# A change to a kernel

A Trainium2 kernel in raw Bass. Each change is traced through the code before it is run; then its result is given, and at the end why.

## The inputs

From the reference program:

~~~python
D_MODEL = 1024
BATCH = 1
SEQ = 256
DEPTH = 1
DEC_BATCH = 1
DEC_SEQ = 64
PAST_LEN = 512
CHUNK = 64
EPS = 1e-6
D_S5 = 512
S5_GROUP = 16
S5_GROUPS = D_S5 // S5_GROUP
S5_STATE = 64
ML_HEADS = 4
ML_HEAD_DIM = 128
D_ML = ML_HEADS * ML_HEAD_DIM
N_EXPERTS = 32
TOP_K = 4
D_FF = 1024
SWIGLU_LIMIT = 7.0
SWIGLU_ALPHA = 1.702
MOE_BLOCK = 128
D_IN = D_S5 + 4 * D_ML + 2 * ML_HEADS + 2 * D_MODEL
kernel_name = 'hybrid_s5_mlstm_moe_stream_step'
~~~

The reference program's inputs, by name, type and shape:

~~~text
x_prompt: float32 [1, 256, 1024]
x_sample: float32 [1, 64, 1024]
state_s5_re: float32 [1, 1, 32, 64]
state_s5_im: float32 [1, 1, 32, 64]
state_ml_C: float32 [1, 1, 4, 128, 128]
state_ml_n: float32 [1, 1, 4, 128]
state_ml_m: float32 [1, 1, 4]
norm_mix: float32 [1, 1024]
w_in: float32 [1, 1024, 4616]
b_ig: float32 [1, 4]
b_fg: float32 [1, 4]
s5_a_re: float32 [1, 32, 64]
s5_a_im: float32 [1, 32, 64]
s5_log_dt: float32 [1, 32]
s5_b_re: float32 [1, 32, 64, 16]
s5_b_im: float32 [1, 32, 64, 16]
s5_c_re: float32 [1, 32, 16, 64]
s5_c_im: float32 [1, 32, 16, 64]
s5_d: float32 [1, 512]
w_s5_glu: float32 [1, 512, 2048]
ml_gn: float32 [1, 512]
w_ml_out: float32 [1, 512, 1024]
w_out: float32 [1, 1024, 1024]
norm_moe: float32 [1, 1024]
w_router: float32 [1, 1024, 32]
b_router: float32 [1, 32]
w_gate_up: float32 [1, 32, 1024, 2048]
b_gate_up: float32 [1, 32, 2048]
w_down: float32 [1, 32, 1024, 1024]
b_down: float32 [1, 32, 1024]
norm_final: float32 [1024]
~~~

## The kernel

This version passes the check below. Parts that the changes do not touch are left out, as marked.

~~~python
from contextlib import ExitStack
import numpy as np
import concourse.bass as bass
from concourse import mybir
P = 128
ALU = mybir.AluOpType
ACT = mybir.ActivationFunctionType
AX_X = mybir.AxisListType.X
F32 = mybir.dt.float32
BF16 = mybir.dt.bfloat16
I32 = mybir.dt.int32
U32 = mybir.dt.uint32
D = 1024
DK = D // P
TP, TS = 256, 64
T = TP + TS
TILES = [(0, 128), (128, 128), (256, 64)]
# ... lines 18 to 21 left out
NJ = S5G * S5P // P
H, HD = 4, 128
NE, TOPK, FF = 32, 4, 1024
FK = FF // P
SLOT = 64
MAXB = -(-T // SLOT)
# ... lines 28 to 38 left out
C_ID, C_TRI, C_ONE, C_SLOT, C_EXP = 0, 128, 256, 384, 512
C_KEEP = 544
# ... lines 41 to 44 left out
CHUNK = 2048
WIDE = 2 * CHUNK
# ... lines 47 to 74 left out
def hybrid_stream_step(nc, a, out):
    with ExitStack() as ctx:
# ... lines 77 to 79 left out
        def S(name):
            if name not in sems:
                sems[name] = ctx.enter_context(nc.semaphore(name))
            return sems[name]
        class Order:
            def __init__(self, eng, name):
                self.eng, self.sem, self.count = eng, S(name), 0
            def start(self, ins):
                self.count += 1
                ins.then_inc(self.sem, 1)
            def wait(self):
                self.eng.wait_ge(self.sem, self.count)
            def __call__(self, ins):
                self.start(ins)
                self.wait()
        FIRST = CHUNKS * WIDE
        big = sb("big", [P, FIRST + 3 * DK * T + 4 * T])
        ring, after = big[:, 0:FIRST], big[:, FIRST:]
        m2 = sb("m2", [P, 12288])
        acc = sb("acc", [P, 3, D])
        uT = sb("uT", [P, 4, T])
        bgu3 = sb("bgu3", [P, 2 * FF], BF16)
        cst = sb("cst", [P, C_KEEP])
        vc = sb("vc", [P, 16])
        st = sb("st", [P, 24])
# ... lines 105 to 107 left out
        cum = sb("cum", [1, NE + 1], I32)
        cumf = sb("cumf", [1, 4, NE + 1])
        psum = ctx.enter_context(nc.psum_tensor("psum", [P, 8, 512], F32))
        PJ = [psum[:, 0], psum[:, 1], psum[:, 4], psum[:, 5]]
        GB, UB, DB, HB, XB, PTB, CB = 0, 1, 2, 3, 4, 5, 6
        XT = (2, 6, 4)
        LB, RB = (5, 2, 7), (3, 6, 2)
        LAST = (CB, GB, DB)
        ident = cst[:, C_ID:C_ID + P]
        ones = cst[:, C_ONE:C_ONE + P]
        def flat(t):
            n = len(t.shape)
            if n == 2:
                return t[:, :]
            names = " ".join("abcde"[:n - 1])
            return t.rearrange(f"p {names} -> p ({names})")
        def cut(ap, *dims):
            names = "abcde"[:len(dims)]
            return ap.rearrange(f"p ({' '.join(names)}) -> p {' '.join(names)}", **dict(zip(names, dims)))
# ... lines 127 to 151 left out
        wg = r.take(DK, 32)
# ... lines 153 to 155 left out
        bnat, bpad = w.take(2, NJ, S5C), w.take(2, NJ, 32)
# ... lines 157 to 194 left out
        osb = w.take(512)
# ... lines 196 to 198 left out
        pt = w.take(T)
# ... lines 200 to 205 left out
        square2 = cut(m2[:, 0:3 * D], 3, D)
        bd3 = cut(w.take(D // 2).bitcast(BF16), 1, D)[0:3 * NE, 0]
        nfb = nmb
# ... lines 209 to 247 left out
        for g in range(4):
            groups.append([(4, 0, w_glu[:, :, 256 * g:256 * g + 256]),
                           (4, 256, w_glu[:, :, D + 256 * g:D + 256 * g + 256])])
# ... lines 251 to 310 left out
                row = 4 * (c - GU_CHUNKS) * P
                src = a["w_down"][0, bass.ds(e, 1), row:row + 4 * P, :].rearrange("a (p k) n -> p (a k n)", k=4)
            eng.dma_start(dst, src).then_inc(S(f"w_landed{k}"), 16)
        @block.sync
# ... lines 315 to 325 stand in the diff
                    dst = cut(wr[:, g % 3], kk, CHUNK // kk)[:, :, c0:c0 + src.shape[2]]
                    sp.dma_start(dst, src).then_inc(S(f"slot_landed{g % 3}"), 16)
                if g == 0:
                    for n, x in ((A_RE, a["s5_a_re"][0]), (A_IM, a["s5_a_im"][0]), (H0R, a["state_s5_re"][0, 0]), (H0I, a["state_s5_im"][0, 0])):
# ... lines 330 to 336 stand in the diff
                    for k, x in enumerate((a["s5_c_re"][0], a["s5_c_im"][0])):
                        sp.dma_start(cnat[:, k], x.rearrange("g c s -> (g c) s").rearrange("(q r) s -> r q s", r=P)).then_inc(S("cnat_landed"), 16)
                    sp.dma_start(c0n, a["state_ml_C"][0, 0].rearrange("h v k -> v h k")).then_inc(S("c0_landed"), 16)
                    sp.dma_start(n0n, a["state_ml_n"][0, 0]).then_inc(S("c0_landed"), 16)
                    sp.dma_start(wg[:, :, 0:H], w_in[:, :, GATE0:GATE0 + H]).then_inc(S("wg_landed"), 16)
                    sp.dma_start(wg[:, :, H:2 * H], w_in[:, :, GATE0 + H:GATE0 + 2 * H]).then_inc(S("wg_landed"), 16)
# ... lines 343 to 346 left out
                    sp.dma_start(flat(prm[0:4, NRM + 1:NRM + 3, :]), a["norm_moe"][0].rearrange("(c q) -> c q", q=2 * P)).then_inc(S("nm_landed"), 16)
# ... lines 348 to 356 left out
                if g == 23:
                    sp.wait_ge(S("hT_read"), NC)
                    sp.wait_ge(S("cn_ready"), NC)
# ... lines 360 to 366 stand in the diff
                if g == 23:
                    sp.wait_ge(S("pj_done"), T_ML)
                    sp.dma_start(wrt, a["w_router"][0].rearrange("(k p) e -> p k e", p=P)).then_inc(S("wrt_landed"), 16)
# ... lines 370 to 383 left out
            def load_expert(turn_, r, peeled=False):
                e = turn_ * TURN + r
                if r != 1 or not peeled:
                    before = sp.value_load(cum[0:1, bass.ds(e - 1, 1)], min_val=0, max_val=NE * MAXB)
# ... lines 388 to 390 left out
                before = sp.value_load(cum[0:1, bass.ds(e, 1)], min_val=1, max_val=NE * MAXB)
# ... lines 392 to 399 left out
            for i, (t0, n) in enumerate(TILES):
                sp.wait_ge(S("y_ready"), i + 1)
                sp.dma_start(y_rows[i], acc[0:n, i, :]).then_inc(S("y_stored"), 16)
            sp.wait_ge(S("y_stored"), 48)
        @block.tensor
        def _(pe):
            def turn(dst, src, n):
                return pe.transpose(dst, src, ident[0:n, 0:n])
            def head(h, n):
                c = C_HEAD - C_KEEP + h * P
# ... lines 410 to 414 left out
            def project(j, g, kk, rhs, col):
# ... lines 416 to 418 left out
                w = cut(wr[:, g % 3], kk, CHUNK // kk)
# ... lines 420 to 422 left out
            def project_v(j, chunks):
# ... lines 424 to 426 left out
                for n, c in enumerate(chunks):
                    for k in range(DK):
                        for hp in range(2):
                            w = cut(wr[:, (6 + hp) % 3], DK, CHUNK // DK)
                            mm = pe.matmul(bank(j)[half(hp), n * 2 * HD:(n + 1) * 2 * HD], xnT[:, k, c * CH:(c + 1) * CH], w[:, k, :],
                                           start=(k == 0), stop=(k == DK - 1), skip_group_check=True)
# ... lines 433 to 522 left out
            def natural(n):
# ... lines 524 to 528 left out
                for i, c in enumerate(range(2 * n, min(2 * n + 2, NC))):
                    for a_ in range(2):
                        for hp in range(2):
                            mm = pe.matmul(psum[half(hp), 6 + n % 2, (2 * i + a_) * HD:(2 * i + a_ + 1) * HD],
                                           kT[:, 2 * hp + a_, c * CH:(c + 1) * CH], ident, start=True, stop=True, skip_group_check=True)
                mm.then_inc(S("nat_done"), 1)
            def scores(a_):
                if a_ == 0:
                    pe.wait_ge(S("nat_read"), 3)
                for c in range(NC):
                    for hp in range(2):
                        mm = pe.matmul(psum[half(hp), 6 + a_, c * CH:(c + 1) * CH], kT[:, 2 * hp + a_, c * CH:(c + 1) * CH],
                                       qT[:, 2 * hp + a_, c * CH:(c + 1) * CH], start=True, stop=True, skip_group_check=True)
# ... lines 542 to 544 left out
            def chunk(c):
                if c > 0:
# ... lines 547 to 550 left out
                    for a_ in range(2):
                        for hp in range(2):
                            h = 2 * hp + a_
                            mm = pe.matmul(psum[half(hp), 4, cols(a_)], qT[:, h, c * CH:(c + 1) * CH], state[:, h, :],
                                           start=True, stop=True, skip_group_check=True)
# ... lines 556 to 561 left out
                for a_ in range(2):
                    for hp in range(2):
                        mm = pe.matmul(psum[:, 6 + hp, cols(a_)], kn[half(hp), c, a_, :], vw[half(hp), a_, :],
                                       start=True, stop=True, skip_group_check=True)
# ... lines 566 to 571 left out
                for a_ in range(2):
                    for hp in range(2):
                        mm = pe.matmul(psum[half(hp), 2 + hp, cols(a_)], wt[half(hp), a_, c, :], vn[half(hp), c, a_, :],
                                       start=True, stop=True, skip_group_check=True)
# ... lines 576 to 593 left out
                for n in range(4):
                    mm = turn(psum[0:NJ, 2, n * P:(n + 1) * P], fin[:, n, :], P)
                mm.then_inc(S("finT"), 1)
            steps = dict(s5_columns=s5_columns, gate_part=gate_part, gate_sum=gate_sum, state_in=state_in,
# ... lines 598 to 604 stand in the diff
                    mm = turn(psum[:, 2 + 2 * i + k // 4, (k % 4) * P:(k % 4) * P + n], xn[0:n, i, k * P:(k + 1) * P], n)
                mm.then_inc(S("xT"), 1)
# ... lines 607 to 612 stand in the diff
                if 12 <= j < 16:
                    project_v(j, ((0, 1), (2,), (3,), (4,))[j - 12])
                else:
                    project(j, j // 2, DK, xnT, (j % 2) * P)
# ... lines 617 to 645 left out
            wo = [wo0] + [cut(wr[:, g % 3], DK, 256) for g in range(G_OUT, G_OUT + 3)]
            def rows_out(i, gg):
                t0, n = TILES[i]
# ... lines 649 to 656 left out
                for k in range(DK):
                    for at in range(0, P, n):
                        c = at // n * w
                        mm = pe.matmul(PJ[j % 2][at:at + n, 0:w], gS[:, k, t0:t0 + n], wo[gg][:, k, c:c + w],
                                       start=(k == 0), stop=(k == DK - 1), skip_group_check=True)
                mm.then_inc(S("pj_done"), 1)
            def x1_turned(i, ks, b, rows_):
                n = TILES[i][1]
                pe.wait_ge(S("x1_ready"), rows_)
                for k in ks:
                    at = (k - ks[0]) * n
                    mm = turn(psum[:, b + at // 512, at % 512:at % 512 + n], acc[0:n, i, k * P:(k + 1) * P], n)
                mm.then_inc(S("xmT"), 1)
            def logits(i, ks):
                n = TILES[i][1]
                for k in ks:
                    mm = pe.matmul(psum[0:n, LB[i], 0:NE], xT[i][:, k, :], wrt[:, k, :],
                                   start=(k == 0), stop=(k == DK - 1), skip_group_check=True)
                return mm
            def rank(i, b):
                n, nb = TILES[i][1], TILES[b][1]
# ... lines 678 to 724 left out
            def combine(g, i):
                t0, n = TILES[i]
# ... lines 727 to 729 left out
                pe.wait_ge(S("added"), 6 * g + (2 * i + 2))
                pe.sem_inc(S("combine_go"), 1)
                for hf in range(2):
                    s64 = slice(SLOT * hf, SLOT * hf + SLOT)
                    mm = pe.matmul(psum[0:n, CB + hf, :], pt[s64, t0:t0 + n], osb[s64, :], start=True, stop=True)
                mm.then_inc(S("combined"), 1)
# ... lines 736 to 742 left out
            def expert(turn_, r):
                e = turn_ * TURN + r
                first = pe.value_load(cum[0:1, bass.ds(e, 1)], min_val=0, max_val=NE * MAXB)
                end = pe.value_load(cum[0:1, bass.ds(e + 1, 1)], min_val=1, max_val=NE * MAXB)
                with pe.Fori(first, end) as g:
                    pe.wait_ge(S("gu_read"), 2 * g + 2)
                    pe.wait_ge(S("xe_ready"), g + 1)
                    for c in range(GU_CHUNKS):
                        pe.wait_ge(S(f"w_landed{slot(r, c)}"), 16 * loads(turn_, r, c))
                        for k in range(2):
                            for gu in range(2):
                                for hf in range(2):
                                    base = slot(r, c) * WIDE + k * CHUNK + gu * FF + hf * 512
                                    mm = pe.matmul(psum[SLOT * hf:SLOT * hf + SLOT, GB + gu, :], xeT[:, GU_CHUNKS * k + c, :], big[:, base:base + 512],
                                                   start=(c + k == 0), stop=(c == GU_CHUNKS - 1 and k == 1), skip_group_check=True)
                                if c == GU_CHUNKS - 1 and k == 1 and gu == 0:
                                    mm.then_inc(S("gate_done"), 1)
                            if c == GU_CHUNKS - 1 and k == 0:
                                pe.wait_ge(S("csel_ready"), g + 1)
                                for gu in range(2):
                                    for hf in range(2):
                                        base = gu * FF + hf * 512
                                        pe.matmul(psum[SLOT * hf:SLOT * hf + SLOT, GB + gu, :], csel, bgu3[0:3 * NE, base:base + 512],
                                                  start=False, stop=False, skip_group_check=True)
# ... lines 767 to 770 left out
                    for i, (t0, n) in enumerate(TILES):
                        mm = turn(psum[:, PTB, t0:t0 + n], pw[0:n, i, :], n)
# ... lines 773 to 780 left out
                    for hf in range(2):
                        mm = pe.matmul(psum[SLOT * hf:SLOT * hf + SLOT, DB, :], csel, bd3[:, hf * 512:(hf + 1) * 512],
                                       start=True, stop=False, skip_group_check=True)
                    mm.then_inc(S("csel_used"), 1)
                    for c in range(DN_CHUNKS):
                        k_down = slot(r, GU_CHUNKS + c)
                        pe.wait_ge(S(f"w_landed{k_down}"), 16 * loads(turn_, r, GU_CHUNKS + c))
                        for m in range(4):
# ... lines 789 to 792 left out
                            for hf in range(2):
                                base = k_down * WIDE + m * D + hf * 512
                                mm = pe.matmul(psum[SLOT * hf:SLOT * hf + SLOT, DB, :], hT[:, m, c, :], big[:, base:base + 512],
                                               start=False, stop=(c == DN_CHUNKS - 1 and m == 3), skip_group_check=True)
# ... lines 797 to 799 left out
                    expert(turn_, r)
            blocks = pe.value_load(cum[0:1, NE:NE + 1], min_val=1, max_val=NE * MAXB)
            pe.wait_ge(S("osb_ready"), blocks + 1)
            pe.wait_ge(S("pt_ready"), blocks + 1)
# ... lines 804 to 813 stand in the diff
            def deviation(i, n, squares):
                act.wait_ge(S("ss"), squares)
                nc.scalar.activation(st[0:n, 6 + i:7 + i], st[0:n, i:i + 1], ACT.Sqrt, bias=st[0:n, 13:14], scale=1.0 / D).then_inc(S("rms"), 1)
            nc.scalar.preload_act_table(ACT.Sqrt)
            for i, (t0, n) in enumerate(TILES):
                act.wait_ge(S(f"x_landed{i}"), 16)
                nc.scalar.activation(xn[0:n, i, :], acc[0:n, i, :], ACT.Square, accum_out=st[0:n, i:i + 1]).then_inc(S("ss"), 1)
# ... lines 821 to 850 left out
            def sines(q):
# ... lines 852 to 855 left out
                sine(sn[:, js, TP:T], sn[:, js, 0:TS], ACT.Sin, scale=2 * PI_IN).then_inc(S("sines"), 1)
                act.wait_ge(S("sines"), 5 * q + 2)
                sine(ct[:, js, TP:T], ct[:, js, 0:TS], ACT.Sin, bias=quarter, scale=-2 * PI_IN).then_inc(S("sines"), 1)
# ... lines 859 to 861 left out
            def state_in(_):
                act.wait_ge(S("setup_turned"), SETUP_STATE)
                do(nc.scalar.copy(cn0[:, :, 0:HD], cut(psum[:, 6, :], H, HD)))
                nc.scalar.copy(cn0[:, :, HD], psum[:, 7, 0:H]).then_inc(S("setup_read"), 1)
            def c_matrix(_):
                act.wait_ge(S("setup_turned"), SETUP_C)
                do(nc.scalar.copy(flat(ctt[:, 0]), psum[:, 6, :]))
                nc.scalar.mul(flat(ctt[:, 1]), psum[:, 7, :], -1.0).then_inc(S("setup_read"), 1)
            def b_matrix(_):
                act.wait_ge(S("setup_turned"), SETUP_B)
                do(nc.scalar.copy(flat(btz[:, 0]), psum[:, 6, :]))
                do(nc.scalar.copy(flat(btz[64:128, 1]), psum[0:64, 7, :]))
                do(nc.scalar.copy(flat(btz[0:64, 1]), psum[64:128, 7, :]))
# ... lines 875 to 879 left out
            def row_columns(_):
# ... lines 881 to 883 left out
                nc.scalar.copy(flat(dec), psum[:, 5, DEC_AT:DEC_AT + H * NC]).then_inc(S("cols_ready"), 1)
# ... lines 885 to 887 left out
            def natural(n):
                act.wait_ge(S("nat_done"), n + 1)
                c1 = min(2 * n + 2, NC)
                nc.scalar.copy(kn[:, 2 * n:c1], cut(psum[:, 6 + n % 2, 0:(c1 - 2 * n) * 2 * HD], c1 - 2 * n, 2, HD)).then_inc(S("nat_read"), 1)
# ... lines 892 to 894 left out
            def states_out(s):
                act.wait_ge(S("co_done"), s + 1)
                nc.scalar.copy(flat(stage[s][0]), psum[:, 6, :]).then_inc(S("co_read"), 1)
# ... lines 898 to 917 left out
            for j in range(T_GLU):
# ... lines 919 to 927 left out
                elif j < 16:
                    c0, n = ((0, 2), (2, 1), (3, 1), (4, 1))[j - 12]
                    act.wait_ge(S("pj_done"), j + 1)
                    nc.scalar.copy(vn[:, c0:c0 + n, :, 0:HD], cut(bank(j)[:, 0:n * 2 * HD], n, 2, HD)).then_inc(S(f"pj_free{j % 2}"), 1)
# ... lines 932 to 977 left out
            for q in range(3):
                r32 = slice(q * NE, (q + 1) * NE)
                nc.scalar.copy(sel[r32], ident[r32, r32][:, :, None].to_broadcast([NE, NE, SLOT])).then_inc(S("sel_ready"), 1)
# ... lines 981 to 985 left out
            def root_table():
                do(nc.scalar.activation(st[0:1, 12:13], ones[0:1, 0:1], ACT.Sqrt))
            root_table()
            def normalised(i):
                n = TILES[i][1]
                act.wait_ge(S("inv_ready"), i + 1)
                x, inv = halves(acc[0:n, i, :]), st[0:n, 9 + i:10 + i]
                nc.scalar.activation(cut(parts[0:n, 0, i, :], 2, D // 2), x, ACT.Copy, scale=inv).then_inc(S("hi_ready"), 1)
                nc.scalar.activation(cut(xm[i][0:n, :], 2, D // 2), x, ACT.Copy, scale=inv).then_inc(S("xm_ready"), 1)
            for i in range(2):
                act.wait_ge(S("x1_ready"), 4 * i + 4)
                nc.scalar.activation(xm[i], acc[:, i, :], ACT.Square, accum_out=st[:, i:i + 1]).then_inc(S("ss"), 1)
# ... lines 998 to 1001 left out
            s64 = slice(0, TS)
            act.wait_ge(S("x1_ready"), 10)
            nc.scalar.activation(scr2[0][s64], acc[s64, 2, 0:512], ACT.Square, accum_out=st[s64, 2:3]).then_inc(S("ss"), 1)
            act.wait_ge(S("ss"), 6)
            do(nc.scalar.activation(st[s64, 14:15], st[s64, 2:3], ACT.Identity, bias=st[s64, 13:14], scale=1.0 / D))
            middle(1, P)
            act.wait_ge(S("x1_ready"), 11)
            nc.scalar.activation(scr2[1][s64, 0:256], acc[s64, 2, 512:768], ACT.Square, accum_out=st[s64, 15:16]).then_inc(S("ss"), 1)
            act.wait_ge(S("ss"), 7)
            do(nc.scalar.activation(st[s64, 16:17], st[s64, 15:16], ACT.Identity, bias=st[s64, 14:15], scale=1.0 / D))
            act.wait_ge(S("x1_ready"), 12)
            nc.scalar.activation(scr2[1][s64, 256:512], acc[s64, 2, 768:1024], ACT.Square, accum_out=st[s64, 17:18]).then_inc(S("ss"), 1)
            act.wait_ge(S("ss"), 8)
            nc.scalar.activation(st[s64, 8:9], st[s64, 17:18], ACT.Sqrt, bias=st[s64, 16:17], scale=1.0 / D).then_inc(S("rms"), 1)
            normalised(2)
            middle(2, TS)
            for i, (t0, n) in enumerate(TILES):
# ... lines 1019 to 1021 left out
                nc.scalar.activation(f8[:, 4:8], t8[:, 0:4], ACT.Exp, bias=f8[:, 8:9], accum_out=f8[:, 9:10]).then_inc(S("top_exp"), 1)
            act.wait_ge(S("cum_ready"), 1)
            nc.scalar.preload_act_table(ACT.Sigmoid)
            with act.Fori(0, NE) as e:
                first = act.value_load(cum[0:1, bass.ds(e, 1)], min_val=0, max_val=NE * MAXB)
                end = act.value_load(cum[0:1, bass.ds(e + 1, 1)], min_val=1, max_val=NE * MAXB)
                with act.Fori(first, end) as g:
                    act.wait_ge(S("gu_read"), 2 * g + 3)
                    nc.scalar.activation(sg, gm, ACT.Sigmoid, scale=ALPHA).then_inc(S("sg_ready"), 1)
                    act.wait_ge(S("turned"), 2 * g + 1)
                    nc.scalar.activation(flat(hT[:, 0:2]), psum[:, HB, 0:2 * P], ACT.Copy).then_inc(S("lo_ready"), 1)
                    act.wait_ge(S("chunks_used"), CHUNKS * g + 2 * CHUNKS)
                    act.wait_ge(S("combined"), 3 * g + 3)
# ... lines 1035 to 1049 stand in the diff
                for par in range(2):
                    c = C_PAR - C_KEEP + par
                    do(nc.gpsimd.tensor_scalar(cpad[:, k, :, par, :], cnat[:, k], cst2[:, c:c + 1], None, ALU.mult))
            pool.sem_inc(S("cpad_ready"), 1)
            pool.wait_ge(S("xnT_ready"), 3)
            nc.gpsimd.memset(vn[:, :, :, HD:HD + 1], 1.0).then_inc(S("vn_ones"), 1)
            def s5_in(j):
# ... lines 1057 to 1070 left out
                tt(hh[:, o, 1, :], hh[:, o, 1, :], ptmp[:, 1, :], ALU.add).then_inc(S("h_ready"), 1)
                pool.wait_ge(S("h_ready"), j + 1)
            def chunk(c):
# ... lines 1074 to 1080 left out
                nc.gpsimd.tensor_tensor(vw, vn[:, c], wcol[:, 1, c, :][:, :, None].to_broadcast([P, 2, HD + 1]),
# ... lines 1082 to 1093 left out
            for name, n in (("cur_set", 1), ("added", 2), ("gu_read", 2), ("lo_ready", 1), ("hi_copied", 1), ("gathered", 1),
# ... lines 1095 to 1097 left out
            do(nc.gpsimd.memset(pt, 0.0))
# ... lines 1099 to 1102 left out
            with pool.Fori(0, NE) as e:
                first = pool.value_load(cum[0:1, bass.ds(e, 1)], min_val=0, max_val=NE * MAXB)
                end = pool.value_load(cum[0:1, bass.ds(e + 1, 1)], min_val=1, max_val=NE * MAXB)
# ... lines 1106 to 1108 left out
                with pool.Fori(first, end) as g:
# ... lines 1110 to 1113 left out
                    for i in range(3):
                        ts(pb[:, i, :], cst[:, C_SLOT:C_SLOT + SLOT], cur[:, i:i + 1], None, ALU.is_equal).then_inc(S("pool_p"), 1)
# ... lines 1116 to 1128 left out
                    for i in range(3):
                        ts(pw[:, i, :], cst[:, C_SLOT:C_SLOT + P], cur[:, i:i + 1], cur[:, 3 + i:4 + i],
                           ALU.is_equal, ALU.mult).then_inc(S("pool_pw"), 1)
# ... lines 1132 to 1136 left out
        def _(dve):
            v = nc.vector
            do = Order(dve, "dve_order")
            def inverse_rms(i, n, k):
                dve.wait_ge(S("rms"), 3 * k + i + 1)
                do(v.reciprocal(st[0:n, 9 + i:10 + i], st[0:n, 6 + i:7 + i]))
                return st[0:n, 9 + i:10 + i]
            def scaled(i):
                n = TILES[i][1]
# ... lines 1146 to 1159 stand in the diff
                                ALU.mult).then_inc(S("xnT_ready"), 1)
            def q(k):
                return prm[:, k, :]
            dve.wait_ge(S("factors"), 1)
            dt = prm[:, LDT, 2:4][:, :, None].to_broadcast([NJ, 2, S5P])
            v.tensor_tensor(cut(q(X0), 2, S5P), cut(q(A_RE), 2, S5P), dt, ALU.mult).then_inc(S("angles"), 1)
            do(v.tensor_tensor(cut(q(DAI), 2, S5P), cut(q(A_IM), 2, S5P), dt, ALU.mult))
            do(v.tensor_scalar(q(X1), q(DAI), 1.0 / TWO_PI, ROUND, ALU.mult, ALU.add))
            do(v.tensor_scalar(q(X1), q(X1), ROUND, None, ALU.subtract))
            do(v.scalar_tensor_tensor(out=q(RED), in0=q(X1), scalar=-PI2_A, in1=q(DAI), op0=ALU.mult, op1=ALU.add))
            do(v.scalar_tensor_tensor(out=q(RED), in0=q(X1), scalar=-PI2_B, in1=q(RED), op0=ALU.mult, op1=ALU.add))
            do(v.scalar_tensor_tensor(out=q(RED), in0=q(X1), scalar=-PI2_C, in1=q(RED), op0=ALU.mult, op1=ALU.add))
# ... lines 1172 to 1174 left out
            do(v.tensor_scalar(q(X2), q(X2), TWO_PI / 4, None, ALU.add))
# ... lines 1176 to 1181 left out
            do(v.tensor_tensor(q(DEN), q(DEN), q(X2), ALU.add))
# ... lines 1183 to 1186 left out
            do(v.tensor_tensor(q(FR), q(FR), q(X2), ALU.add))
# ... lines 1188 to 1192 left out
            dve.sem_inc(S("prm_ready"), 1)
            def s5_columns(_):
                dve.wait_ge(S("prmT"), 1)
# ... lines 1196 to 1202 stand in the diff
                    do(v.tensor_tensor(btmp2[:, n], bnat[:, k], f, ALU.mult))
                for par in range(2):
                    s, c = slice(64 * par, 64 * par + 64), slice(S5C * par, S5C * par + S5C)
                    do(v.tensor_tensor(bpad[s, 0, :, c], btmp2[s, 0], btmp2[s, 1], ALU.subtract))
                    do(v.tensor_tensor(bpad[s, 1, :, c], btmp2[s, 2], btmp2[s, 3], ALU.add))
                dve.sem_inc(S("bpad_ready"), 1)
            def moe_norm(_):
                dve.wait_ge(S("nm_turned"), 1)
                v.tensor_copy(flat(nmc), psum[:, 2, 0:NJ]).then_inc(S("nmc_ready"), 1)
            def doubled(x, k, m):
                def span(b):
                    return x[:, :, b:b + m]
                by = x[:, :, m - 1:m].to_broadcast([P, x.shape[1], m])
                do(v.tensor_tensor(span(m), span(0), by, ALU.add))
                do(v.tensor_scalar(k, span(m), ROUND, ROUND, ALU.add, ALU.subtract))
# ... lines 1218 to 1232 left out
            def gate_scan(_):
# ... lines 1234 to 1236 left out
                seg = cst2[0:H, C_SEG - C_KEEP:C_SEG - C_KEEP + T]
                do(v.tensor_tensor_scan(R[R_B], seg, R[R_LF], 0.0, ALU.mult, ALU.add))
                do(v.tensor_tensor_scan(R[R_M][:, 0:TP], R[R_LF][:, 0:TP], R[R_IG][:, 0:TP], 0.0, ALU.add, ALU.max))
                do(v.tensor_tensor_scan(R[R_M][:, TP:T], R[R_LF][:, TP:T], R[R_IG][:, TP:T], bcol[0:H, 1:2], ALU.add, ALU.max))
# ... lines 1241 to 1244 left out
                do(v.tensor_tensor(wi[:, 1:NCP, :], al[:, 1:NCP, :], m[:, 0:NCP - 1, CH - 1:CH].to_broadcast([H, NCP - 1, CH]), ALU.add))
                do(v.tensor_scalar(wi[:, NCP, :], al[:, NCP, :], bcol[0:H, 1:2], None, ALU.add))
                do(v.tensor_tensor(by_chunk(R_WE), by_chunk(R_A), al[:, :, CH - 1:CH].to_broadcast([H, NC, CH]), ALU.add))
                dve.sem_inc(S("wexp"), 1)
            def decay_matrix(a_):
                dve.wait_ge(S("dm_done"), a_ + 1)
                mask = cst2[:, C_CAUSAL - C_KEEP:C_CAUSAL - C_KEEP + CH][:, None, :].to_broadcast([P, NC, CH])
                v.tensor_tensor(wt[:, a_], cut(psum[:, 6 + a_, 0:T], NC, CH), mask, ALU.add).then_inc(S("dm_read"), 1)
            def s5_in(j):
# ... lines 1254 to 1264 left out
                do.wait()
                do.start(v.tensor_tensor(zz[:, b, 0, :], zz[:, b, 0, :], dtmp[:, 0, :], ALU.add))
# ... lines 1267 to 1273 left out
                do.wait()
# ... lines 1275 to 1280 left out
            def weigh(a_):
                dve.wait_ge(S("sc_done"), a_ + 1)
                dve.wait_ge(S("wt_ready"), a_ + 1)
                v.tensor_tensor(flat(wt[:, a_]), psum[:, 6 + a_, 0:T], flat(wt[:, a_]), ALU.mult).then_inc(S("st_ready"), 1)
# ... lines 1285 to 1288 left out
            def chunk(c):
# ... lines 1290 to 1293 left out
                else:
# ... lines 1295 to 1299 left out
                    do.wait()
# ... lines 1301 to 1309 left out
                for hp in range(2):
                    r64 = slice(CH * hp, CH * hp + CH)
                    inner = cut(psum[r64, 2 + hp, 0:2 * (HD + 1)], 2, HD + 1)
                    if c == 0:
                        do.start(v.tensor_copy(num[r64], inner))
                    else:
                        do.start(v.tensor_tensor(num[r64], num[r64], inner, ALU.add))
                do.wait()
# ... lines 1318 to 1324 left out
                do(v.tensor_tensor(hn, num[:, :, 0:HD], d2[:, :, None].to_broadcast([P, 2, HD]), ALU.mult))
                for a_ in range(2):
                    do.start(v.bn_stats(bns[:, a_, :], hn[:, a_, :]))
                do.wait()
                for a_ in range(2):
                    do.start(v.bn_aggr(mv[:, a_, :], bns[:, a_, :]))
                do.wait()
                v.tensor_scalar(d2, mv[:, :, 1], EPS, None, ALU.add).then_inc(S("var_ready"), 1)
# ... lines 1333 to 1337 left out
                do.wait()
                dve.sem_inc(S("hn_ready"), 1)
            def turn(c):
# ... lines 1341 to 1346 left out
                do.wait()
# ... lines 1348 to 1367 left out
            for i in range(DK):
# ... lines 1369 to 1371 left out
                    v.tensor_tensor(bias, bias, bias3[i // 2 - 1], ALU.subtract).then_inc(S("bias_rest"), 1)
                dve.wait_ge(S("pj_done"), j + 1)
                if i > 1:
                    dve.wait_ge(S("mix_ready"), i - 1)
                v.tensor_tensor(gtmp[i % 2], bank(j)[:, 0:T], gM[:, i, :], ALU.mult).then_inc(S(f"pj_free{j % 2}"), 1)
                dve.wait_ge(S(f"pj_free{j % 2}"), j // 2 + 1)
                v.tensor_tensor(gS[:, i, :], gS[:, i, :], gtmp[i % 2], ALU.add).then_inc(S("mix_ready"), 1)
            dve.wait_ge(S("res_landed"), 48)
            def turned_rows(i, ks, b, done):
                n = TILES[i][1]
                dve.wait_ge(S("xmT"), done)
                if i == 1:
                    dve.wait_ge(S("logits"), 1)
                src = cut(flat(psum[:, b:b + 2, :])[:, 0:n * len(ks)], len(ks), n)
                v.tensor_copy(xT[i][:, ks[0]:ks[-1] + 1, :], src).then_inc(S("xT_ready"), 1)
            def residual(i, gg):
                n = TILES[i][1]
# ... lines 1389 to 1391 left out
                for at in range(0, P, n):
                    c = 256 * gg + at // n * w
                    x = acc[0:n, i, c:c + w]
                    do.start(v.tensor_tensor(x, x, PJ[j % 2][at:at + n, 0:w], ALU.add))
                do.wait()
                dve.sem_inc(S(f"pj_free{j % 2}"), 1)
                dve.sem_inc(S("x1_ready"), 1)
            def inverse(i):
                inverse_rms(i, TILES[i][1], 1)
                dve.sem_inc(S("inv_ready"), 1)
            def first_rest(i):
                n = TILES[i][1]
# ... lines 1404 to 1406 left out
            def last_rest(i):
                n = TILES[i][1]
                dve.wait_ge(S("mid_ready"), i + 1)
                v.tensor_tensor(parts[0:n, 2, i, :], xm[i][0:n, :], parts[0:n, 1, i, :], ALU.subtract).then_inc(S("parts_ready"), 1)
            exps = cst[:, C_EXP:C_EXP + NE]
            def of(i):
                n = TILES[i][1]
                return [n] + [x[0:n] for x in top[i]]
            def choose(i):
                n, lg, t8, i8, f8 = of(i)
                dve.wait_ge(S("logits"), i + 1)
                do(v.scalar_tensor_tensor(out=lg, in0=psum[0:n, LB[i], 0:NE], scalar=st[0:n, 9 + i:10 + i], in1=brt[0:n, :],
                                          op0=ALU.mult, op1=ALU.add))
# ... lines 1420 to 1423 left out
                for k in range(TOPK):
                    if k == 0:
                        do(v.tensor_scalar(m, exps[0:n, :], f8[:, 0:1], None, ALU.is_equal))
                    else:
                        do(v.scalar_tensor_tensor(out=m, in0=exps[0:n, :], scalar=f8[:, k:k + 1], in1=m, op0=ALU.is_equal, op1=ALU.add))
                dve.sem_inc(S("mask_ready"), 1)
                v.tensor_scalar(f8[:, 8:9], t8[:, 0:1], -1.0, None, ALU.mult).then_inc(S("top_ready"), 1)
            def rank_table(i):
                n = TILES[i][1]
                dve.wait_ge(S("ranks"), i + 1)
                do(v.scalar_tensor_tensor(out=tab[0:n, :, i], in0=psum[0:n, RB[i], 0:NE], scalar=1.0, in1=msk[0:n, i, :],
                                          op0=ALU.add, op1=ALU.mult))
# ... lines 1436 to 1476 left out
            for i in range(3):
                do.start(v.tensor_scalar(pb[:, i, :], cst[:, C_SLOT:C_SLOT + SLOT], tab[:, 0, i:i + 1], None, ALU.is_equal))
            do.wait()
# ... lines 1480 to 1482 left out
            do(v.tensor_scalar(cumf[:, 0, 1:], cnt, float(SLOT), 1.0, ALU.is_gt, ALU.add))
            for b in range(2, MAXB):
                do(v.scalar_tensor_tensor(out=cumf[:, (b - 1) % 2, 1:], in0=cnt, scalar=float(b * SLOT), in1=cumf[:, b % 2, 1:],
                                          op0=ALU.is_gt, op1=ALU.add))
            do(v.tensor_tensor_scan(cumf[:, 2, 1:], ones[0:1, 0:NE], cumf[:, (MAXB - 2) % 2, 1:], 0.0, ALU.mult, ALU.add))
            do(v.tensor_copy(cum[:, :], cumf[:, 2, :]))
            dve.sem_inc(S("cum_ready"), 1)
            def x_columns(g):
                dve.wait_ge(S("gathered"), g + 2)
                v.tensor_tensor(xeT, cut(psum[:, XB, :], DK, SLOT), nmc[:, 1, :][:, :, None].to_broadcast([P, DK, SLOT]),
                                ALU.mult).then_inc(S("xe_ready"), 1)
            def add(g, i):
                n = TILES[i][1]
                dve.wait_ge(S("combined"), 3 * g + (i + 1))
                for hf in range(2):
                    x = acc[0:n, i, hf * 512:(hf + 1) * 512]
                    v.tensor_tensor(x, x, psum[0:n, CB + hf, :], ALU.add).then_inc(S("added"), 1)
# ... lines 1500 to 1503 left out
            with dve.Fori(0, NE) as e:
                first = dve.value_load(cum[0:1, bass.ds(e, 1)], min_val=0, max_val=NE * MAXB)
                end = dve.value_load(cum[0:1, bass.ds(e + 1, 1)], min_val=1, max_val=NE * MAXB)
                with dve.Fori(first, end) as g:
                    for i in range(3):
                        add(g, i)
# ... lines 1510 to 1517 left out
                    v.scalar_tensor_tensor(out=flat(hm), in0=um, scalar=1.0, in1=sg, op0=ALU.add, op1=ALU.mult).then_inc(S("hm_ready"), 1)
                    dve.wait_ge(S("pt_done"), g + 2)
                    v.tensor_copy(pt, psum[:, PTB, 0:T]).then_inc(S("pt_ready"), 1)
# ... lines 1521 to 1541 stand in the diff
        "s5_c_re", "s5_c_im", "s5_d", "w_s5_glu", "ml_gn", "w_ml_out", "w_out", "norm_moe", "w_router",
        "b_router", "w_gate_up", "b_gate_up", "w_down", "b_down", "norm_final"]
_STATES = [(1, 1, S5G, S5P), (1, 1, S5G, S5P), (1, 1, H, HD, HD), (1, 1, H, HD), (1, 1, H)]
_OUTS = [(1, TP, D), (1, TS, D)] + _STATES + _STATES
def kernel(**inputs):
# ... lines 1547 to 1552 left out
    for name in _INS + ["consts"]:
        x = shape_constants() if name == "consts" else _np.ascontiguousarray(inputs[name])
# ... lines 1555 to 1560 left out
~~~

## The check

Each version is built for the chip and then run in the instruction-level simulator with its race detector on. The run must end, and the outputs must be finite and agree with the reference within bounds. A version can fail by a data race, a semaphore race, a deadlock, NaN or inf, wrong values, a read of memory that it has not written, or a refusal by the build. The simulator fills memory that was never written with NaN and refuses most reads of bytes that still belong to an earlier tile.

## Change 1, to the kernel above

~~~diff
--- before.py
+++ after.py
@@ -315,11 +315,12 @@
         def _(sp):
             for i, (t0, n) in enumerate(TILES):
                 sp.dma_start(acc[0:n, i, :], x_rows[i]).then_inc(S(f"x_landed{i}"), 16)
-            sp.dma_start(cst[:, :], a["consts"][:, 0:C_KEEP]).then_inc(S("cst_landed"), 16)
             sp.dma_start(vecs[0:8, :], a["norm_mix"][0].rearrange("(k p) -> k p", p=P)).then_inc(S("vecs_landed"), 16)
             sp.dma_start(vecs[8:12, :], a["s5_d"][0].rearrange("(k p) -> k p", p=P)).then_inc(S("vecs_landed"), 16)
             sp.dma_start(vecs[12:16, :], a["ml_gn"][0].rearrange("(k p) -> k p", p=P)).then_inc(S("vecs_landed"), 16)
             for g, dmas in enumerate(groups):
+                if g == 1:
+                    sp.dma_start(cst[:, P:C_KEEP], a["consts"][:, P:C_KEEP]).then_inc(S("cst_landed"), 16)
                 if g >= 3:
                     sp.wait_ge(S("group_used"), g - 2)
                 for kk, c0, src in dmas:
@@ -330,7 +331,7 @@
                         sp.dma_start(prm[:, n, :], by_tile(x)).then_inc(S("prm_landed"), 16)
                     sp.dma_start(prm[:, LDT, 0:2], a["s5_log_dt"][0].rearrange("(j g) -> j g", g=2)).then_inc(S("prm_landed"), 16)
                 if g == 2:
-                    sp.wait_ge(S("wg_zero"), 1)
+                    sp.wait_ge(S("filled"), 3)
                     sp.dma_start(cst2, a["consts"][:, C_KEEP:C_ALL]).then_inc(S("cst2_landed"), 16)
                     for k, x in enumerate((a["s5_b_re"][0], a["s5_b_im"][0])):
                         sp.dma_start(bnat[:, k], x.rearrange("g s c -> (g s) c").rearrange("(j r) c -> r j c", r=P)).then_inc(S("bnat_landed"), 16)
@@ -360,7 +361,7 @@
                     sp.wait_ge(S("co_read"), 4)
                     for i, (t0, n) in enumerate(TILES):
                         sp.dma_start(acc[0:n, i, :], x_rows[i]).then_inc(S("res_landed"), 16)
-                    sp.dma_start(nfb, a["norm_final"].rearrange("(a d) -> a d", a=1).to_broadcast([P, D])).then_inc(S("nfb_landed"), 16)
+                    sp.dma_start(nfb, a["norm_final"].rearrange("(a d) -> a d", a=1).to_broadcast([P, D])).then_inc(S("res_landed"), 16)
                 if g == 25:
                     sp.wait_ge(S("pj_done"), T_OUT)
                     sp.dma_start(brt, a["b_router"][0:1, :].to_broadcast([P, NE])).then_inc(S("wrt_landed"), 16)
@@ -598,7 +599,7 @@
                          c_matrix=c_matrix, b_matrix=b_matrix, row_columns=row_columns, decay_matrix=decay_matrix,
                          s5_in=s5_in, s5_out=s5_out, natural=natural, scores=scores, chunk=chunk, turn=turn_chunk,
                          states_out=states_out, s5_out_states=s5_out_states, moe_norm=moe_norm)
-            pe.wait_ge(S("cst_landed"), 16)
+            pe.wait_ge(S("filled"), 2)
             for i, (t0, n) in enumerate(TILES):
                 pe.wait_ge(S("xn_ready"), i + 1)
                 for k in range(DK):
@@ -607,6 +608,7 @@
                 if i == 0:
                     pe.wait_ge(S("vecs_landed"), 48)
                     turn(psum[:, 0, 0:16], vecs, 16).then_inc(S("vcT"), 1)
+            pe.wait_ge(S("cst_landed"), 16)
             pe.wait_ge(S("xnT_ready"), 3)
             pe.wait_ge(S("vc_ready"), 1)
             for j in range(T_GLU):
@@ -804,10 +806,15 @@
             pe.wait_ge(S("added"), 6 * blocks + 2)
             pe.sem_inc(S("combine_go"), 1)
             for i, (t0, n) in enumerate(TILES):
+                if i == 2:
+                    for hf in range(2):
+                        pe.matmul(psum[0:n, LAST[i] + hf, :], ident[:, 0:n], acc[:, i, hf * 512:(hf + 1) * 512],
+                                  start=True, stop=False, skip_group_check=True)
                 for hf in range(2):
                     s64 = slice(SLOT * hf, SLOT * hf + SLOT)
-                    mm = pe.matmul(psum[0:n, LAST[i] + hf, :], pt[s64, t0:t0 + n], osb[s64, :], start=True, stop=True)
-                mm.then_inc(S("combined"), 1)
+                    mm = pe.matmul(psum[0:n, LAST[i] + hf, :], pt[s64, t0:t0 + n], osb[s64, :], start=(i < 2), stop=True,
+                                   skip_group_check=True)
+                mm.then_inc(S("sums"), 1)
         @block.scalar
         def _(act):
             do = Order(act, "act_order")
@@ -1035,15 +1042,26 @@
                     nc.scalar.activation(osb, psum[:, DB, :], ACT.Copy).then_inc(S("osb_ready"), 1)
             root_table()
             for i, (t0, n) in enumerate(TILES):
-                act.wait_ge(S("acc_ready"), i + 1)
-                nc.scalar.activation(square2[0:n, i, :], acc[0:n, i, :], ACT.Square, accum_out=st[0:n, i:i + 1]).then_inc(S("ss"), 1)
+                if i == 2:
+                    act.wait_ge(S("sums"), 3)
+                else:
+                    act.wait_ge(S("acc_ready"), i + 1)
+                x = cut(acc[:, i, :], 2, 512) if i < 2 else psum[0:n, LAST[i]:LAST[i] + 2, :]
+                nc.scalar.activation(cut(square2[0:n, i, :], 2, 512), x, ACT.Square, accum_out=st[0:n, i:i + 1]).then_inc(S("ss"), 1)
                 deviation(i, n, 8 + i + 1)
             act.wait_ge(S("states_stored"), 160)
         @block.gpsimd
         def _(pool):
             do = Order(pool, "pool_order")
-            nc.gpsimd.memset(wg, 0.0).then_inc(S("wg_zero"), 1)
-            nc.gpsimd.memset(bpad, 0.0).then_inc(S("bpad_zero"), 1)
+            nc.gpsimd.memset(ident, 1.0).then_inc(S("filled"), 1)
+            pool.wait_ge(S("filled"), 1)
+            nc.gpsimd.affine_select(ident, ident, [[-1, P]], ALU.is_equal, 0.0, base=0, channel_multiplier=1).then_inc(S("filled"), 1)
+            pool.wait_ge(S("filled"), 2)
+            nc.gpsimd.memset(wg, 0.0).then_inc(S("filled"), 1)
+            pool.wait_ge(S("filled"), 3)
+            nc.gpsimd.memset(bpad, 0.0).then_inc(S("filled"), 1)
+            pool.wait_ge(S("filled"), 4)
+            do(nc.gpsimd.memset(acc[TS:P, 2, :], 0.0))
             pool.wait_ge(S("cnat_landed"), 32)
             pool.wait_ge(S("cst2_landed"), 16)
             for k in range(2):
@@ -1146,14 +1164,12 @@
                 inv = inverse_rms(i, n, 0)
                 v.tensor_scalar(xn[0:n, i, :], acc[0:n, i, :], inv, None, ALU.mult).then_inc(S("xn_ready"), 1)
             v.memset(st[:, 13:14], EPS).then_inc(S("eps_set"), 1)
-            scaled(0)
-            scaled(1)
+            for i in range(3):
+                scaled(i)
             dve.wait_ge(S("vcT"), 1)
             v.tensor_copy(vc[:, :], psum[:, 0, 0:16]).then_inc(S("vc_ready"), 1)
             dve.wait_ge(S("vc_ready"), 1)
             for i, (t0, n) in enumerate(TILES):
-                if i == 1:
-                    scaled(2)
                 dve.wait_ge(S("xT"), i + 1)
                 src = cut(flat(psum[:, 2 + 2 * i:4 + 2 * i, :]), DK, P)[:, :, 0:n]
                 v.tensor_tensor(xnT[:, :, t0:t0 + n], src, vc[:, 0:DK][:, :, None].to_broadcast([P, DK, n]),
@@ -1196,7 +1212,7 @@
                 v.tensor_copy(flat(pcol), psum[:, 2, 0:6 * NJ]).then_inc(S("pcol_ready"), 1)
                 dve.wait_ge(S("pcol_ready"), 1)
                 dve.wait_ge(S("bnat_landed"), 32)
-                dve.wait_ge(S("bpad_zero"), 1)
+                dve.wait_ge(S("filled"), 4)
                 fr = pcol[:, M_FR, :][:, :, None].to_broadcast([P, NJ, S5C])
                 fi = pcol[:, M_FI, :][:, :, None].to_broadcast([P, NJ, S5C])
                 for n, (f, k) in enumerate(((fr, 0), (fi, 1), (fr, 1), (fi, 0))):
@@ -1521,21 +1537,20 @@
                     x_columns(g + 1)
                     dve.wait_ge(S("turned"), 2 * g + 2)
                     v.tensor_copy(flat(hT[:, 2:4]), psum[:, UB, 0:2 * P]).then_inc(S("hi_copied"), 1)
-            blocks = dve.value_load(cum[0:1, NE:NE + 1], min_val=1, max_val=NE * MAXB)
-            dve.wait_ge(S("nfb_landed"), 16)
-            def last_adds(i):
-                n = TILES[i][1]
-                dve.wait_ge(S("combined"), 3 * blocks + (i + 1))
+            dve.wait_ge(S("res_landed"), 64)
+            for i in range(2):
+                dve.wait_ge(S("sums"), i + 1)
                 for hf in range(2):
-                    x = acc[0:n, i, hf * 512:(hf + 1) * 512]
-                    v.tensor_tensor(x, x, psum[0:n, LAST[i] + hf, :], ALU.add).then_inc(S("added"), 1)
-                dve.wait_ge(S("added"), 6 * blocks + (2 * i + 4))
+                    x = acc[:, i, hf * 512:(hf + 1) * 512]
+                    do.start(v.tensor_tensor(x, x, psum[:, LAST[i] + hf, :], ALU.add))
+                do.wait()
                 dve.sem_inc(S("acc_ready"), 1)
-            for i in range(3):
-                last_adds(i)
             for i, (t0, n) in enumerate(TILES):
                 inv = inverse_rms(i, n, 2)
-                v.scalar_tensor_tensor(out=acc[0:n, i, :], in0=acc[0:n, i, :], scalar=inv, in1=nfb[0:n, :],
+                if i == 2:
+                    dve.wait_ge(S("sums"), 3)
+                x = acc[0:n, i, :] if i < 2 else flat(psum[0:n, LAST[i]:LAST[i] + 2, :])
+                v.scalar_tensor_tensor(out=acc[0:n, i, :], in0=x, scalar=inv, in1=nfb[0:n, :],
                                        op0=ALU.mult, op1=ALU.mult).then_inc(S("y_ready"), 1)
 _INS = ["x_prompt", "x_sample", "state_s5_re", "state_s5_im", "state_ml_C", "state_ml_n", "state_ml_m",
         "norm_mix", "w_in", "b_ig", "b_fg", "s5_a_re", "s5_a_im", "s5_log_dt", "s5_b_re", "s5_b_im",
~~~

### Trace

1. Hunks in order.
 - SP drops the full `cst` load. At `g == 1` it loads columns P:C_KEEP under `cst_landed`.
 - SP at `g == 2` waits `filled` 3 in place of `wg_zero` 1.
 - SP at `g == 23`: the `nfb` load now increments `res_landed` in place of `nfb_landed`.
 - PE waits `filled` 2 before the x turns, and `cst_landed` 16 after them.
 - PE tail: tile 2 gets two K=128 matmuls `ident[:, 0:n]` × `acc[:, 2, ...]` into banks 2 and 3. The tail's `combined` becomes `sums`.
 - ACT tail: the Square of tile 2 reads PSUM banks 2 and 3.
 - Pool: fills `ident`, then `wg`, `bpad`, and `acc[TS:P, 2, :]`.
 - DVE head: `scaled(2)` moves ahead of the vc copy. `bpad_zero` becomes `filled` 4.
 - DVE tail: waits `res_landed` 64, adds tiles 0 and 1 only, and reads tile 2 from PSUM in the last product.

2. Identity on Pool. Is `ident` complete before PE turns with it? Pool runs memset 1.0 (`filled` 1), `pool.wait_ge(S("filled"), 1)`, then affine_select with value p − i, keeping the input where that equals 0 and filling 0.0 elsewhere (`filled` 2). That gives the 128×128 identity. The wait between the two is needed, because the Trainium skill says consecutive Pool instructions do not order the Q7 cores. PE waits `filled` 2. The later DMA writes columns 128 to 543, so it does not touch `ident`, which is columns 0 to 127.

3. Can `filled` be met by a wrong increment? There are four increments, all by Pool, each followed by a wait for 1, 2, 3, 4 before the next. Value 3 therefore means `wg` is zero, and 4 means `bpad` is zero. SP's wait for 3 and DVE's wait for 4 match the old meanings.

4. The rest of `cst`. The x turns and the vecs turn use only `ident`. PE's `cst_landed` wait stands before the projections, so its users of `ones` and the triangle come later. One DMA makes the whole count of 16. Any waits of other engines on `cst_landed` would be in omitted lines; the count they could see is still 16. No deadlock follows from the move either: `g == 1` precedes the first `group_used` wait, which is at `g >= 3`.

5. DVE head. `scaled(2)` needs `x_landed2` and ACT's `rms` 3, neither of which depends on `xT` or `vcT`. PE's turn of tile 2 waits `xn_ready` 3, now supplied earlier. No cycle.

6. `res_landed`. At `g == 23` SP issues, back to back on its queue:
 `sp.dma_start(acc[0:n, i, :], x_rows[i]).then_inc(S("res_landed"), 16)` for i = 0, 1, 2, then
 `sp.dma_start(nfb, ...).then_inc(S("res_landed"), 16)`.
 No wait stands between the third and the fourth. The total is 64. Who waits on this name? The tail's `dve.wait_ge(S("res_landed"), 64)`, the full sum, which is sound. There is also an unchanged line ahead of the residual section: `dve.wait_ge(S("res_landed"), 48)`. Before the change 48 was the full sum of the three x loads.

7. Can the wait for 48 now be met without all x rows? Each DMA contributes up to 16 separate +1 writes from engines that finish independently, and on HWDGE the sequencer posts 16 − k at once when k engines take part. The Trainium skill states that completion is not FIFO per issuing engine, and that two DMAs in flight sharing one semaphore can satisfy a wait before the earlier one has landed. Example, by the sums alone: x tiles 0 and 1 (32) and `nfb` (16) make 48 without tile 2. A mix such as 16 + 16 + 10 + 6 does the same while `acc[0:64, 2, :]` is still being written.

8. Is the `nfb` DMA perhaps held back until DVE has passed 48? The `g == 23` branch shows nothing between the lines. SP issues the load immediately, and no wait there depends on DVE having passed the residual's start. Both groups are therefore in flight while DVE waits. Could another wait close the read of x? `residual` reads `acc[0:n, i, ...]` and adds the bank; its lines 1389 to 1391 are out, but the printed 48 wait is the one that speaks of the rows. That wait can be met by different sets of increments: a semaphore race that holds on every schedule, since the fourth increment is never ordered with the wait.

9. Tail on PE. `added` starts at 2 and gains 6 per block, so `6 * blocks + 2` means every loop add into `acc`, tile 2 included, is done. The K=128 matmul reads rows 64 to 127 of `acc[:, 2, :]`. Pool wrote them 0.0, and any other finite content is multiplied by the zeros of `ident[64:128, 0:64]`. Omitted views may alias `acc`, since SP waits `co_read` before reloading it; that cannot be settled from the print.

10. Tail accumulation. For tile 2 bank 2 gets start=True from the identity product, then the `pt`/`osb` half with start=False; bank 3 likewise. One group per bank, so no bits are cleared midway. The two K=64 halves are different row tiles, but they go to different banks.

11. Tail readers. ACT waits `sums` 3, then squares banks 2 and 3. DVE reads those banks only after `rms` 9, which follows `ss` 11 from that Square, so no bank is read by both at once. DVE's write of `acc[0:64, 2, :]` comes after `sums` 3, when PE has finished reading it. One PSUM input with SBUF `nfb` is legal. `acc_ready` reaches 2, and ACT asks only for 1 and 2. `combined` now ends at 3 × blocks in the loop, and ACT's last loop wait is for exactly that.

12. Forecast: the identity, the `filled` ladder and the PSUM tail all close. The fault is the `nfb` load sharing `res_landed` with the x reload while `wait_ge(..., 48)` stays. Its consequence would be a race on `acc`, but the first thing broken is the wait itself, which three of four unordered DMAs can meet. A semaphore race is expected.

Verdict before the run: it fails with a semaphore race (chance of passing: 5 in 100).

### Result

The version failed with a semaphore race.

~~~text
SemaphoreRace: DVE (I-4409) waits for semaphore $125 res_landed >= 48, which can be met by SP (I-142) (incremented it to 16), SP (I-143) (incremented it to 32), SP (I-144) (incremented it to 48) and also by SP (I-143) (incremented it to 32), SP (I-144) (incremented it to 48), SP (I-145) (incremented it to 64): on hardware the wait may pass after either.
~~~

## Trying a fix

Step 7 found it: I-142 to I-144 are the three x reloads and I-145, reaching 64, is the `nfb` load. Three of the four can make 48. Waiting for 64 leaves one set and keeps the merged semaphore.

~~~diff
--- before.py
+++ after.py
@@ -1393,5 +1393,5 @@
                 dve.wait_ge(S(f"pj_free{j % 2}"), j // 2 + 1)
                 v.tensor_tensor(gS[:, i, :], gS[:, i, :], gtmp[i % 2], ALU.add).then_inc(S("mix_ready"), 1)
-            dve.wait_ge(S("res_landed"), 48)
+            dve.wait_ge(S("res_landed"), 64)
             def turned_rows(i, ks, b, done):
                 n = TILES[i][1]
~~~

Four DMAs of 16 make exactly 64, so the residual wait now counts every increment. The `nfb` load is issued right behind the reloads with no wait between, so no deadlock arises. The later wait for 64 stays true. Risks left are a left-out wait on `res_landed` and the fill of `acc[TS:P, 2, :]`, should a left-out view share those rows. Both seem unlikely, so a pass is expected. Chance of passing: 83 in 100.

The patched version passed the check.

The pass confirms that the wait for all four increments ends the ambiguity; the patched version was not run on a chip. It cures the fault and keeps the merged semaphore. It gives up the overlap between the residual section and the `nfb` load, which the printed lines of that section do not read, and leaves the later wait for 64 redundant. A separate `nfb_landed` would do too. The risks named from left-out lines did not show.

## Why change 1 failed

The deciding rule is on the Trainium skill's DMA page: loads in flight that share a semaphore finish in no fixed order, so only the full sum shows that a given one has landed. Before the change the separate `nfb_landed` kept the residual's wait equal to the exact total.

A chip could be harmed by the failing version: the residual adds could read and write rows of `acc` that SP's load has not yet filled (not run).

The trace in hindsight. The forecast of a semaphore race was right, and steps 6 to 8 decided it. One reason is wrong: step 2 calls the wait between the memset and the affine_select needed because consecutive Pool instructions do not order the Q7 cores. That hazard is a core reading partitions that a different core wrote. Both instructions start at partition 0 and cover all 128, so each core reads only what it wrote itself. The identity that step 2 derives stands, and the fault does not depend on this.

The first example in step 7, two x tiles plus `nfb`, gives 32 + 16 = 48; it is a different trio from the one in the message but the same fault. The pass of the patched version shows that the `filled` ladder, the moved `cst` load and the PSUM tail of tile 2 raise no objection in the simulator; it settles nothing about the chip. Step 9 left open what omitted views might alias `acc`, step 8 left lines of `residual` unread, and steps 4 and 5 touch waits that are partly left out.

To carry over. When a DMA is moved onto a semaphore that other loads already use, list every existing wait on that name, the unchanged ones included: a wait for less than the new total of loads in flight no longer says which of them have landed. A load whose increment is ordered after the wait, or after the increments that the wait counts, may share the name.
